# A change to a kernel

A Trainium2 kernel in Tile for eight cores. Each change is traced through the code before it is run; then its result is given, and at the end why.

## The inputs

From the reference program:

~~~python
D_MODEL = 1024
BATCH = 1
SEQ = 512
DEPTH = 1
SSM_HEADS = 16
SSM_HEAD_DIM = 64
SSM_D_INNER = SSM_HEADS * SSM_HEAD_DIM
SSM_GROUPS = 2
SSM_STATE = 128
SSM_CONV_DIM = SSM_D_INNER + 2 * SSM_GROUPS * SSM_STATE
GDN_HEADS = 8
GDN_HEAD_K = 128
GDN_HEAD_V = 128
GDN_K_DIM = GDN_HEADS * GDN_HEAD_K
GDN_V_DIM = GDN_HEADS * GDN_HEAD_V
GDN_QKV_DIM = 2 * GDN_K_DIM + GDN_V_DIM
CONV_K = 4
CHUNK = 64
FFN_HIDDEN = -(-8 * D_MODEL // (3 * 256)) * 256
EPS = 1e-6
IN_SPLIT_SIZES = (SSM_D_INNER, SSM_CONV_DIM, SSM_HEADS,
                  GDN_QKV_DIM, GDN_V_DIM, GDN_HEADS, GDN_HEADS,
                  D_MODEL, D_MODEL)
IN_DIM = sum(IN_SPLIT_SIZES)
IN_SPLIT_IDX = tuple(int(i) for i in np.cumsum(IN_SPLIT_SIZES)[:-1])
kernel_name = "hybrid_ssd_gdn_gated_merge_block"
_first_inputs = setup_float32
_narrow_inputs = setup_float32
~~~

The reference program's inputs, by name, type and shape, before any split over the cores:

~~~text
x: bfloat16 [1, 512, 1024]
norm_mix_w: bfloat16 [1, 1024]
w_in: bfloat16 [1, 1024, 8736]
ssm_conv_w: bfloat16 [1, 4, 1536]
ssm_conv_b: bfloat16 [1, 1536]
ssm_dt_bias: bfloat16 [1, 16]
ssm_a_log: bfloat16 [1, 16]
ssm_d: bfloat16 [1, 16]
ssm_norm_w: bfloat16 [1, 1024]
gdn_conv_w: bfloat16 [1, 4, 3072]
gdn_a_log: bfloat16 [1, 8]
gdn_dt_bias: bfloat16 [1, 8]
gdn_norm_w: bfloat16 [1, 128]
w_proj_ssm: bfloat16 [1, 1024, 1024]
w_proj_gdn: bfloat16 [1, 1024, 1024]
w_out: bfloat16 [1, 1024, 1024]
norm_ffn_w: bfloat16 [1, 1024]
w_ffn_in: bfloat16 [1, 1024, 5632]
w_ffn_down: bfloat16 [1, 2816, 1024]
final_norm_w: bfloat16 [1024]
~~~

## The kernel

This version passes the check below. Parts that the changes do not touch are left out, as marked.

~~~python
from concourse import mybir, bass
from concourse.alu_op_type import AluOpType as A
from concourse.replica_groups import PhysicalAddress, get_dma_mask_from_physical, logical_to_physical_core_id
F = mybir.ActivationFunctionType
BF = mybir.dt.bfloat16
F32 = mybir.dt.float32
SYNC = mybir.DependencyInfo(mybir.DependencyClass.Sync, mybir.DependencyReason.DATA)
NOSYNC = mybir.DependencyInfo(mybir.DependencyClass.NoSync, mybir.DependencyReason.SCHED_ONLY)
C_ZS, C_XS, C_B, C_C, C_DT = 0, 1024, 2048, 2304, 2560
C_Q, C_K, C_V = 2576, 3600, 4624
C_ZG, C_A, C_BETA = 5648, 6672, 6680
C_GS, C_GG = 6688, 7712
EPS = 1e-6
def input_shard_spec():
    ax = ("core_a", "core_b", "hbm")
    return {
        "ssm_dt_bias": (None, ax),
        "ssm_a_log": (None, ax),
        "ssm_d": (None, ax),
        "gdn_a_log": (None, ax),
        "gdn_dt_bias": (None, ax),
    }
def kernel(tc, ins, outs):
    nc = tc.nc
    V, S, PE, G = nc.vector, nc.scalar, nc.tensor, nc.gpsimd
    pid = nc.partition_id()
    grp = pid // 4
    out = outs[0]
    def nosync(after, before):
        tc.add_manual_dep(after.ins, before.ins.name, NOSYNC, reason="act table phase")
    with tc.sbuf_pool(name="sb", bufs=1) as sb, tc.psum_pool(name="ps", bufs=1) as ps:
        _n = [0]
        def T(shape, dt=BF, name=None, tag=None, bufs=1):
            _n[0] += 1
            if tag:
                return sb.tile(shape, dt, name=name or f"t{_n[0]}", tag=tag, bufs=bufs)
            return sb.tile(shape, dt, name=name or f"t{_n[0]}")
        def TB(shape, dt=BF, name=None):
            return T(shape, dt, name, tag="two_k", bufs=24)
        def TT(shape=(128, 512), dt=BF):
            return T(list(shape), dt, tag="tmp", bufs=5)
        def P(tag, shape, dt=F32, bufs=2):
            _n[0] += 1
            return ps.tile(shape, dt, name=f"p{_n[0]}", tag=tag, bufs=bufs)
        gsR, ggR = T([128, 8, 64], name="gsR"), T([128, 8, 64], name="ggR")
        ysR, ygR = T([128, 8, 64], name="ysR"), T([128, 8, 64], name="ygR")
        x2A, x2B = T([128, 4, 8, 64], name="x2A"), T([128, 4, 8, 64], name="x2B")
        rall = T([128, 8, 64], F32, name="rall")
        HS = [128, 128, 96]
        actR = [T([HS[t], 8, 64], name=f"actR{t}") for t in range(3)]
        shared = [t[:] for t in (gsR, ggR, ysR, ygR, x2A, x2B, rall, *actR)]
        with tc.collective(replica_groups=[list(range(8))], shared_outs=shared, sems=12) as cc:
            def a2a(dst, src, sem):
                inc = cc.remote_dma_broadcast_einops(dst[:], src[:], remote_sem=cc.sems[sem], rearrange="R p S f -> S p R f")
                cc.wait_inc(cc.sems[sem], inc, acquire=[dst[:]])
            def ag(dst, src, sem, pat):
                inc = cc.remote_dma_broadcast_einops(dst[:], src[:], remote_sem=cc.sems[sem], repeat=pat)
                cc.wait_inc(cc.sems[sem], inc, acquire=[dst[:]])
            ident = T([128, 128], name="ident")
            ones = T([128, 128], name="ones")
            V.memset(ones[:], 1.0)
            G.affine_select(out=ident[:], in_=ones[:], pattern=[[1, 128]], compare_op=A.is_equal, fill=0.0,
                            base=0, channel_multiplier=-1)
            epsc = T([128, 2], F32, name="epsc")
            V.memset(epsc[:, 0:1], EPS)
            V.memset(epsc[:, 1:2], 128.0 * EPS * EPS)
            half = T([128, 4], F32, name="half")
# ... lines 68 to 73 left out
            grow = T([4, 3, 128], name="grow")
            nc.scalar.dma_start(out=grow[:], in_=ins["gdn_conv_w"][0].rearrange("t (b c) -> t b c", b=3)[:, :, bass.ds(pid * 128, 128)])
            win = ins["w_in"][0].rearrange("(k p) c -> p k c", p=128)
            w = {}
            def wload(nm, off):
                w[nm] = TB([128, 8, 128], name="w_" + nm)
                nc.sync.dma_start(out=w[nm][:], in_=win[:, :, bass.ds(off, 128)])
            wab = T([128, 8, 4], name="wab")
            nc.sync.dma_start(out=wab[:, :, 0:2], in_=win[:, :, bass.ds(pid * 2 + C_DT, 2)])
            nc.sync.dma_start(out=wab[:, :, 2:3], in_=win[:, :, bass.ds(pid + C_A, 1)])
            nc.sync.dma_start(out=wab[:, :, 3:4], in_=win[:, :, bass.ds(pid + C_BETA, 1)])
            wload("k", pid * 128 + C_K)
            bias4 = T([128, 3], name="bias4")
            alog = T([128, 3], name="alog")
            dcol = T([128, 1], name="dcol")
            nc.sync.dma_start(out=bias4[:, 0:2], in_=ins["ssm_dt_bias"][0:1, :].to_broadcast([128, 2]))
            nc.sync.dma_start(out=bias4[:, 2:3], in_=ins["gdn_dt_bias"][0:1, :].to_broadcast([128, 1]))
            nc.sync.dma_start(out=alog[:, 0:2], in_=ins["ssm_a_log"][0:1, :].to_broadcast([128, 2]))
            nc.sync.dma_start(out=alog[:, 2:3], in_=ins["gdn_a_log"][0:1, :].to_broadcast([128, 1]))
            wload("q", pid * 128 + C_Q)
            wload("v", pid * 128 + C_V)
            srow = T([5, 3, 128], name="srow")
            scw, scb = ins["ssm_conv_w"][0], ins["ssm_conv_b"]
            for i, off in enumerate((pid * 128, grp * 128 + 1024, grp * 128 + 1280)):
                G.dma_start(out=srow[0:4, i, :], in_=scw[:, bass.ds(off, 128)])
                G.dma_start(out=srow[4:5, i, :], in_=scb[:, bass.ds(off, 128)])
            wload("xs", pid * 128 + C_XS)
            wload("B", grp * 128 + C_B)
            wload("C", grp * 128 + C_C)
            wload("zs", pid * 128 + C_ZS)
            wload("zg", pid * 128 + C_ZG)
            lrow = T([17, 128], name="lrow")
            nc.sync.dma_start(out=lrow[0:8], in_=ins["norm_ffn_w"][0].rearrange("(k p) -> k p", p=128))
            nc.sync.dma_start(out=lrow[8:16], in_=ins["ssm_norm_w"][0].rearrange("(k p) -> k p", p=128))
            nc.sync.dma_start(out=lrow[16:17], in_=ins["gdn_norm_w"][:, :])
            wload("gs", pid * 128 + C_GS)
            nc.sync.dma_start(out=dcol[0:64, :], in_=ins["ssm_d"][:, 0:1].to_broadcast([64, 1]))
            nc.sync.dma_start(out=dcol[64:128, :], in_=ins["ssm_d"][:, 1:2].to_broadcast([64, 1]))
            wload("gg", pid * 128 + C_GG)
            xo = TB([128, 1024], name="xo")
            nc.sync.dma_start(out=xo[0:64], in_=ins["x"][0, bass.ds(pid * 64, 64), :])
            fwb = T([128, 512], name="fwb")
            for h in range(2):
                nc.sync.dma_start(out=fwb[h * 64:(h + 1) * 64, :],
                                  in_=ins["final_norm_w"][h * 512:(h + 1) * 512].unsqueeze(0).to_broadcast([64, 512]))
            bulk = []
            def bload(**kw):
                d = nc.sync.dma_start(**kw)
                if len(bulk) >= 4:
                    tc.add_manual_dep(d.ins, bulk[-4].ins.name, SYNC, reason="bound the queue ahead of the exchanges")
                bulk.append(d)
                return d
            wps, wpg, wo = (T([128, 8, 1024], name=n) for n in ("wps", "wpg", "wo"))
            for t, key in ((wps, "w_proj_ssm"), (wpg, "w_proj_gdn"), (wo, "w_out")):
                src = ins[key][0].rearrange("(k p) c -> p k c", p=128)
                for k in range(8):
                    bload(out=t[:, k], in_=src[:, k])
            wf = T([128, 8, 2, 352], name="wf")
            fsrc = ins["w_ffn_in"][0].rearrange("(k p) c -> p k c", p=128)
            for k in range(0, 8, 4):
                bload(out=wf[:, k:k + 4, 0, :], in_=fsrc[:, k:k + 4, bass.ds(pid * 352, 352)])
                bload(out=wf[:, k:k + 4, 1, :], in_=fsrc[:, k:k + 4, bass.ds(pid * 352 + 2816, 352)])
            tri = T([128, 128], name="tri")
            G.affine_select(out=tri[:], in_=ones[:], pattern=[[1, 128]], compare_op=A.is_ge, fill=0.0,
# ... lines 138 to 143 left out
            for l in range(7):
# ... lines 145 to 152 left out
                G.affine_select(out=m[:], in_=m[:], pattern=[[2 * b, nb], [0, 2 * b]], compare_op=A.is_ge, fill=0.0,
                                base=b - 1, channel_multiplier=-1)
                lmask.append(m)
            Pb, M = [None], [None]
            for l in range(1, 7):
                MP = TB([128, 2, 4, 128], name=f"MP{l}")
                G.memset(MP[:, 1], 0.0)
                Pb.append(MP[:, 1])
                M.append(MP[:, 0])
            ub = [T([128, 515], name=f"u{i}") for i in range(2)]
            for t in ub:
                V.memset(t[:, 0:3], 0.0)
            S.preload_act_table_set("natural_log_exp_and_others")
            def nv(i):
                return i.rearrange("p a b -> p (a b)")
            ss = T([128, 5], F32, name="ss")
# ... lines 169 to 173 left out
            CW = {"q": 8, "k": 12, "v": 16, "xs": 20, "B": 26, "C": 32}
            diag = {}
            def mkdiag(nm, eng):
                diag[nm] = T([128, 4, 128], name="dg_" + nm)
                for j in range(4):
                    cw = cols[:, CW[nm] + j:CW[nm] + j + 1]
                    if eng is V:
                        V.tensor_scalar(diag[nm][:, j, :], in0=ident[:], scalar1=cw, scalar2=None, op0=A.mult)
                    else:
                        G.tensor_scalar(diag[nm][:, j, :], in0=ident[:], scalar1=cw, scalar2=1.0, op0=A.mult, op1=A.mult)
            def sqA(src, o):
                S.activation(junkA[:, 0:src.shape[1]], src, F.Square, accum_out=o)
            def sqV(src, o):
                V.scalar_tensor_tensor(junkV[:, 0:src.shape[1]], in0=src, scalar=1.0, in1=src, op0=A.mult, op1=A.mult, accum_out=o)
            def proj1(pm, nm, k):
                PE.matmul(pm[:], lhsT=w[nm][:, k, :], rhs=hT[:, k, :], start=(k == 0), stop=(k == 7))
            ENG = mybir.EngineType
# ... lines 191 to 209 left out
                def hproj(k):
                    proj1(pmk, "k", k)
                    for c in range(4):
                        PE.matmul(pab[:, c, :], lhsT=hT[:, k, c * 128:(c + 1) * 128], rhs=wab[:, k, :],
                                  start=(k == 0 and c == 0), stop=(k == 7), skip_group_check=True)
# ... lines 215 to 232 left out
            def fill(n=1):
                for _ in range(n):
                    if fillq:
                        fillq.pop(0)()
            st = {}
            def f_proj(nm, post):
                def f(k):
                    if k == 0:
                        st[nm] = P("mm", [128, 512])
                    proj1(st[nm], nm, k)
                    if k == 7 and post is not None:
                        post(st[nm])
                return [lambda k=k: f(k) for k in range(8)]
            def f_conv(i, nm, post):
                def f(j):
                    if j == 0:
                        st["c" + nm] = P("ms", [128, 512])
                    PE.matmul(st["c" + nm][:], lhsT=diag[nm][:, j, :], rhs=ub[i][:, j:j + 512], start=(j == 0), stop=(j == 3))
                    if j == 3:
                        post(st["c" + nm])
                return [lambda j=j: f(j) for j in range(4)]
            def ucopy(i, pm, eng):
                (S.copy if eng is S else V.tensor_copy)(ub[i][:, 3:515], pm[:])
            u4 = T([128, 4, 4], F32)
# ... lines 257 to 267 left out
            def xact(*a, **kw):
                i = S.activation(*a, **kw)
                nosync(i, pxt)
                explist.append(i)
                return i
# ... lines 273 to 284 left out
            KQ = T([128, 2, 512], name="KQ")
            def tsilu(dst, pcv):
                th = T([128, 512], F32, tag="f2k", bufs=2)
                xact(th[:], pcv[:], F.Tanh, scale=0.5)
                V.scalar_tensor_tensor(dst, in0=th[:], scalar=1.0, in1=pcv[:], op0=A.add, op1=A.mult)
# ... lines 290 to 297 left out
            EG, E = [None] * 2, [None] * 3
            def rows(h, tag):
                pr = P(tag, [128, 4, 128])
                for c in range(4):
                    PE.matmul(pr[:, c, :], lhsT=ghi[:, h, c:c + 1].to_broadcast([128, 128]), rhs=tri[:], start=(c == 0), stop=False,
                              skip_group_check=True)
                    PE.matmul(pr[:, c, :], lhsT=glo[:, h, c:c + 1].to_broadcast([128, 128]), rhs=tri[:], start=False, stop=True,
                              skip_group_check=True)
                return pr
            def decay(h, pr):
                PE.matmul(pr[:], lhsT=ident[:], rhs=neg[:].unsqueeze(1).to_broadcast([128, 4, 128]), start=False, stop=True,
                          skip_group_check=True)
                E[h] = T([128, 4, 128], name=f"E{h}")
                for c in range(4):
                    xact(E[h][:, c, :], pr[:, c, :], F.Exp, bias=ngc[:, h * 4 + c:h * 4 + c + 1])
# ... lines 313 to 322 left out
            mp1 = []
            def silu(o, i, **kw):
                if pls[0] is None:
                    pls[0] = S.preload_act_table_set("silu_and_others")
                    for a in explist + mp1:
                        nosync(pls[0], a)
                a = S.activation(o, i, F.Silu, **kw)
                nosync(a, pls[0])
                silus.append(a)
                return a
# ... lines 333 to 358 left out
            def b4(t):
                return t[:].unsqueeze(1).to_broadcast([128, 4, 128])
            M[0] = TT((128, 4, 128))
            V.tensor_tensor(M[0][:], AKk[:], b4(lmask[0]), op=A.mult)
            UT = TB([128, 2, 4, 128], name="UT")
# ... lines 364 to 373 left out
            def egs(h, tag):
                pr = rows(h, tag)
                EG[h] = T([128, 512], name=f"EG{h}")
                xact(EG[h][:], nv(pr[:]), F.Exp)
                return pr
# ... lines 379 to 383 left out
            TAG = ("cA", "cB")
# ... lines 385 to 392 left out
            VK = T([128, 4, 2, 128], name="VK")
# ... lines 394 to 416 left out
            zgi = []
            def zgpost(pm):
                silu(zg[:], pm[:])
                zgi.append(G.tensor_scalar(zg[:], in0=zg[:], scalar1=cols[:, 54:55], scalar2=1.0, op0=A.mult, op1=A.mult))
# ... lines 421 to 428 left out
            def ev(ap3, b, odd):
                return ap3.rearrange("p c (n h r) -> p c n h r", h=2, r=b)[:, :, :, odd, :]
            for l in range(1, 7):
# ... lines 432 to 484 left out
                if l == 2:
                    pqn = P("ms", [128, 4, 128], BF)
                    for c in (1, 2, 3):
                        PE.transpose(pqn[:, c, :], KQ[:, 1, c * 128:(c + 1) * 128], ident[:])
                    S.copy(qn[:, 1:4], pqn[:, 1:4])
                fill(4)
            pxn = P("ms", [128, 4, 2, 64], BF)
            for c in range(4):
                PE.transpose(nv(pxn[:, c]), xsT[:, c * 128:(c + 1) * 128], ident[:])
            xdt, xdec = T([128, 4, 2, 64], name="xdt"), T([128, 4, 2, 64], name="xdec")
            last_sb = V.tensor_tensor(xdt[:], pxn[:], sp3[:, :, 0:2].unsqueeze(3).to_broadcast([128, 4, 2, 64]), op=A.mult)
            last_pool = G.tensor_tensor(xdec[:], xdt[:], ex3[:, 1, 0:8].rearrange("p (h c) -> p c h", h=2).unsqueeze(3).to_broadcast([128, 4, 2, 64]),
                            op=A.mult)
            pvn = P("ms", [128, 4, 128], BF)
            for c in range(4):
                PE.transpose(pvn[:, c, :], vT[:, c * 128:(c + 1) * 128], ident[:])
            for c in range(4):
                V.tensor_scalar(VK[:, c, 0, :], in0=pvn[:, c, :], scalar1=sqs[:, c:c + 1], scalar2=None, op0=A.mult)
            fill(3)
            XW = T([128, 4, 2, 128], name="XW")
            for hf in range(2):
# ... lines 506 to 508 left out
                if hf == 0:
                    S.copy(XW[:, 0:2], px[:])
                else:
                    V.tensor_copy(XW[:, 2:4], px[:])
            fill(3)
            pst = P("ms", [128, 3, 128])
            for c in range(3):
                PE.matmul(pst[:, c, :], lhsT=Bn[:, c, :], rhs=nv(xdec[:, c]), start=True, stop=True)
            Sm = [None] * 4
            Sm[1] = T([128, 2, 64], name="Sm1")
            S.copy(nv(Sm[1][:]), pst[:, 0, :])
            for c in (1, 2):
                Sm[c + 1] = T([128, 2, 64], name=f"Sm{c + 1}")
                for h in range(2):
                    V.scalar_tensor_tensor(Sm[c + 1][:, h, :], in0=Sm[c][:, h, :], scalar=ex3[:, 2, h * 4 + c:h * 4 + c + 1],
                                           in1=pst[:, c, h * 64:(h + 1) * 64], op0=A.mult, op1=A.add)
            Sg = [None] + [T([128, 128], name=f"Sg{c}") for c in range(1, 4)]
            Ph = T([128, 2, 128], name="Ph")
            pS = P("cA", [128, 128])
            pPh = P("cB", [128, 2, 128])
            PE.matmul(pS[:], lhsT=kd[:, 0], rhs=XW[:, 0, 0], start=True, stop=True)
            for c in (1, 2):
                PE.matmul(pPh[:, c - 1], lhsT=XW[:, c, 1], rhs=kd[:, c], start=True, stop=True)
            S.copy(Sg[1][:], pS[:])
            for c in (1, 2):
                V.scalar_tensor_tensor(Ph[:, c - 1], in0=ident[:], scalar=ex3[:, 2, 8 + c:9 + c], in1=pPh[:, c - 1],
                                       op0=A.mult, op1=A.add)
            pZ = P("cB", [128, 3, 128])
            for c in (1, 2, 3):
                PE.matmul(pZ[:, c - 1], lhsT=XW[:, c, 1], rhs=AKq[:, c], start=True, stop=False)
                PE.matmul(pZ[:, c - 1], lhsT=qn[:, c], rhs=dgq[:, c], start=False, stop=True)
            Z = T([128, 3, 128], name="Z")
            S.copy(Z[:], pZ[:])
            fill(2)
            for c in (1, 2):
                pS_ = P("cA", [128, 128])
                PE.matmul(pS_[:], lhsT=kd[:, c], rhs=XW[:, c, 0], start=True, stop=False)
                PE.matmul(pS_[:], lhsT=Ph[:, c - 1], rhs=Sg[c][:], start=False, stop=True)
                S.copy(Sg[c + 1][:], pS_[:])
                fill(2)
            py = P("ms", [128, 4, 128])
            for c in range(4):
                for h in range(2):
                    o = py[h * 64:(h + 1) * 64, c, :]
                    PE.matmul(o, lhsT=xdt[:, c, h, :], rhs=Mh[h][:, c, :], start=True, stop=(c == 0))
                    if c:
                        PE.matmul(o, lhsT=Sm[c][:, h, :], rhs=Cg[h][:, c * 128:(c + 1) * 128], start=False, stop=True)
            ysum = TT()
            dcf = T([128, 1], F32)
            nosync(V.tensor_copy(dcf[:], dcol[:]), last_sb)
            V.scalar_tensor_tensor(ysum[:], in0=xsT[:], scalar=dcf[:], in1=nv(py[:]), op0=A.mult, op1=A.add)
            ys = T([128, 8, 64], name="ys")
            V.tensor_tensor(nv(ys[:]), ysum[:], zs[:], op=A.mult)
            a2a(ysR, ys, 0)
            po = P("cB", [128, 4, 128])
            for c in range(4):
                PE.matmul(po[:, c, :], lhsT=XW[:, c, 0], rhs=AKq[:, c], start=True, stop=(c == 0))
                if c:
                    PE.matmul(po[:, c, :], lhsT=Sg[c][:], rhs=Z[:, c - 1], start=False, stop=True)
            osq = TT()
            S.activation(osq[:], nv(po[:]), F.Square, scale=0.5)
            pn = P("cA", [128, 512])
            sd128 = T([128, 128], name="sd128")
            V.tensor_scalar(sd128[:], in0=ones[:], scalar1=0.064 * 0.064, scalar2=None, op0=A.mult)
            PE.matmul(pn[:], lhsT=sd128[:], rhs=qsq[:], start=True, stop=False)
            while fillq:
                fill(1)
            PE.matmul(pn[:], lhsT=ones[:], rhs=osq[:], start=False, stop=True)
            man.__exit__(None, None, None)
            pl = S.preload_act_table_set("natural_log_exp_and_others")
            for a in silus:
                nosync(pl, a)
            def lact(*a, **kw):
                i = S.activation(*a, **kw)
                nosync(i, pl)
                return i
            e1s = {}
            def gate_mm(nm):
                for f in f_proj(nm, None):
                    f()
            def gate_clamp(nm):
                e1s[nm] = T([128, 512], F32, tag="f2k", bufs=2)
                V.tensor_scalar(e1s[nm][:], in0=st[nm][:], scalar1=-80.0, scalar2=None, op0=A.max)
            def gate_act(nm, dst, sem):
                e1 = e1s[nm]
                lact(e1[:], e1[:], F.Exp, scale=-1.0)
                lact(e1[:], e1[:], F.Ln, bias=1.0)
                sg = T([128, 8, 64], name="sg_" + nm)
                lact(nv(sg[:]), e1[:], F.Exp, scale=-1.0)
                a2a(dst, sg, sem)
            with tc.manual_schedule(engines={ENG.PE, ENG.DVE, ENG.Activation}):
                lno = T([128, 512], F32, tag="f2k", bufs=2)
                lact(lno[:], pn[:], F.Ln, scale=1.0 / 128, bias=epsc[:, 1:2])
                Rg = T([128, 512], name="Rg")
                lact(Rg[:], lno[:], F.Exp, scale=-0.5)
                gate_mm("gs")
                gate_clamp("gs")
                sq = TT((128, 8, 64))
                V.tensor_tensor(sq[:], ysR[:], ysR[:], op=A.mult)
                psn = P("ms", [128, 2, 64])
                for g in range(2):
                    for r in range(4):
                        PE.matmul(psn[:, g, :], lhsT=ones[:], rhs=sq[:, g * 4 + r, :], start=(r == 0), stop=(r == 3))
                lns = T([128, 2, 64], F32)
                i_ = S.activation(lns[:], psn[:], F.Ln, scale=1.0 / 512, bias=epsc[:, 0:1])
                nosync(i_, pl)
                rs = T([128, 2, 64])
                S.activation(rs[:], lns[:], F.Exp, scale=-0.5)
                ysw = TT((128, 8, 64))
                sn0 = 46
                V.tensor_tensor(ysw[:], ysR[:], cols[:, sn0:sn0 + 8].unsqueeze(2).to_broadcast([128, 8, 64]), op=A.mult)
                yt = TT()
                V.scalar_tensor_tensor(yt[:], in0=nv(po[:]), scalar=0.5, in1=Rg[:], op0=A.mult, op1=A.mult)
                yg = T([128, 8, 64], name="yg")
                V.tensor_tensor(nv(yg[:]), yt[:], zg[:], op=A.mult)
                a2a(ygR, yg, 3)
                ysn = T([128, 2, 4, 64])
                V.tensor_tensor(ysn[:], ysw[:].rearrange("p (g r) f -> p g r f", g=2),
                                rs[:].unsqueeze(2).to_broadcast([128, 2, 4, 64]), op=A.mult)
                gate_act("gs", gsR, 1)
                gate_mm("gg")
                gate_clamp("gg")
                gate_act("gg", ggR, 2)
            pair = T([128, 128], F32, name="pair")
            nosync(V.tensor_copy(pair[:], ident[:]), last_sb)
            V.tensor_copy(pair[0:64, 64:128], ident[0:64, 0:64])
            V.tensor_copy(pair[64:128, 0:64], ident[64:128, 64:128])
            for k in range(8):
                wi = G.tensor_scalar(wf[:, k].rearrange("p a b -> p (a b)"), in0=wf[:, k].rearrange("p a b -> p (a b)"),
                                scalar1=cols[:, 38 + k:39 + k], scalar2=1.0, op0=A.mult, op1=A.mult)
                nosync(wi, zgi[0])
            pxo = P("ms", [128, 8, 64], BF)
            for k in range(8):
                PE.transpose(pxo[:, k, :], xo[0:64, k * 128:(k + 1) * 128], ident[0:64, 0:64])
            xoT = T([128, 8, 64], name="xoT")
            V.tensor_copy(xoT[:], pxo[:])
            first = []
            def tproj(wt, rhs, hf, tag):
                pm = P(tag, [128, 4, 64])
                for m in range(4):
                    for k in range(8):
                        mm = hf * 4 + m
                        first.append(PE.matmul(pm[:, m, :], lhsT=wt[:, k, mm * 128:(mm + 1) * 128], rhs=rhs(k), start=(k == 0), stop=(k == 7)))
                return pm
            wd = [[None] * 8 for _ in range(3)]
            dsrc = ins["w_ffn_down"][0].rearrange("(r h) c -> h r c", h=352)
            def wdload(i, gate=None):
                t, r = i // 8, i % 8
                wd[t][r] = TB([128, 1024], name=f"wd{t}_{r}")
                d = bload(out=wd[t][r][0:HS[t]], in_=dsrc[t * 128:t * 128 + HS[t], r])
                if gate is not None:
                    tc.add_manual_dep(d.ins, gate.ins.name, SYNC, reason="bulk load after the exchange")
            for i in range(8):
                wdload(i)
            m1, m2, mg = TT((128, 8, 64)), TT((128, 8, 64)), T([128, 8, 64], name="mg")
            for hf in range(2):
                hs = slice(hf * 4, hf * 4 + 4)
                pS_ = tproj(wps, lambda k: ysn[:, k // 4, k % 4, :], hf, "mm")
                V.tensor_tensor(m1[:, hs], pS_[:], gsR[:, hs], op=A.mult)
            for hf in range(2):
                hs = slice(hf * 4, hf * 4 + 4)
                pG_ = tproj(wpg, lambda k: ygR[:, k, :], hf, "mm")
                V.tensor_tensor(m2[:, hs], pG_[:], ggR[:, hs], op=A.mult)
                if hf == 0:
                    for i in range(8, 13):
                        wdload(i, first[64])
                V.tensor_tensor(mg[:, hs], m1[:, hs], m2[:, hs], op=A.add)
            x2b = [T([128, 4, 64], name=f"x2b{i}") for i in range(2)]
            sq2 = TT((128, 8, 64))
            for hf in range(2):
                pm = P("cA" if hf == 0 else "cB", [128, 4, 64])
                for k0 in (0, 4):
                    for m in range(4):
                        mm = hf * 4 + m
                        for k in range(k0, k0 + 4):
                            PE.matmul(pm[:, m, :], lhsT=wo[:, k, mm * 128:(mm + 1) * 128], rhs=mg[:, k, :],
                                      start=(k == 0 and m == 0), stop=(k == 7), skip_group_check=True)
                V.tensor_tensor(x2b[hf][:], pm[:], xoT[:, hf * 4:hf * 4 + 4, :], op=A.add)
                V.tensor_tensor(sq2[:, hf * 4:hf * 4 + 4, :], x2b[hf][:], x2b[hf][:], op=A.mult)
                ag((x2A, x2B)[hf], x2b[hf], 4 + hf, "R p k f -> S p k R f")
            pr2 = P("ms", [128, 64])
            for k in range(8):
                pr2i = PE.matmul(pr2[:], lhsT=ones[:], rhs=sq2[:, k, :], start=(k == 0), stop=(k == 7))
            ln2, rr = T([128, 64], F32), T([128, 64], F32, name="rr")
            i_ = S.activation(ln2[:], pr2[:], F.Ln, scale=1.0 / 1024, bias=epsc[:, 0:1])
            nosync(i_, pl)
            e2 = S.activation(rr[:], ln2[:], F.Exp, scale=-0.5)
            ag(rall, rr, 6, "R p f -> S p R f")
            rf = rall[:].rearrange("p r f -> p (r f)")
            pwk = P("cA", [128, 512])
            for i in range(6):
                wk = PE.matmul(pwk[:], lhsT=wo[:, 0, 0:128], rhs=wo[:, 0, 0:512], start=True, stop=True)
                nosync(wk, pr2i)
            pl2 = S.preload_act_table(F.Silu)
            nosync(pl2, e2)
            def xk(k):
                t = x2A if k < 4 else x2B
                return t[:, k % 4].rearrange("p r f -> p (r f)")
            fl = []
            x2i = None
            for t in range(3):
                n = HS[t]
                pgu = []
                for gu in range(2):
                    pm = P("mm" if gu == 0 else "ms", [128, 512])
                    for k in range(8):
                        x2i_ = PE.matmul(pm[0:n, :], lhsT=wf[:, k, gu, t * 128:t * 128 + n], rhs=xk(k), start=(k == 0), stop=(k == 7))
                    pgu.append(pm)
                    if x2i is None:
                        x2i = x2i_
                        for i in range(13, 24):
                            wdload(i, x2i)
                gr = T([128, 512], F32, tag="f2k", bufs=2)
                V.tensor_tensor(gr[0:n], pgu[0][0:n], rf[0:n], op=A.mult)
                sg = TT()
                i_ = S.activation(sg[0:n], gr[0:n], F.Silu)
                nosync(i_, pl2)
                fl.append(i_)
                sr = TT()
                V.tensor_tensor(sr[0:n], sg[0:n], rf[0:n], op=A.mult)
                act_ = TT((128, 8, 64))
                act = act_[0:n]
                V.tensor_tensor(act.rearrange("p a b -> p (a b)"), pgu[1][0:n], sr[0:n], op=A.mult)
                a2a(actR[t], act_[0:n], 7 + t)
            pd = P("cA", [128, 512])
            for hf in range(2):
                o = pd[hf * 64:(hf + 1) * 64]
                for m in range(4):
                    PE.matmul(o[:, m * 128:(m + 1) * 128], lhsT=x2b[hf][:, m, :], rhs=ident[:], start=(m == 0), stop=False,
                              skip_group_check=True)
            for t in range(3):
                for r in range(8):
                    for hf in range(2):
                        PE.matmul(pd[hf * 64:(hf + 1) * 64], lhsT=actR[t][:, r, :], rhs=wd[t][r][0:HS[t], hf * 512:(hf + 1) * 512],
                                  start=False, stop=(t == 2 and r == 7), skip_group_check=True)
            pl3 = S.preload_act_table_set("natural_log_exp_and_others")
            for a in fl:
                nosync(pl3, a)
            jk = TT()
            sf = T([128, 1], F32)
            i_ = S.activation(jk[:], pd[:], F.Square, accum_out=sf[:])
            nosync(i_, pl3)
            pf = P("ms", [128, 1])
            PE.matmul(pf[:], lhsT=pair[:], rhs=sf[:], start=True, stop=True)
            lf, rfin = T([128, 1], F32), T([128, 1], F32)
            S.activation(lf[:], pf[:], F.Ln, scale=1.0 / 1024, bias=epsc[:, 0:1])
            S.activation(rfin[:], lf[:], F.Exp, scale=-0.5)
            of = [T([128, 256], name=f"of{i}") for i in range(2)]
            land = [t[:].rearrange("p k r f -> p (k r f)").rearrange("p (r c) -> p r c", r=8) for t in (x2A, x2B)]
            ov = out[0].rearrange("(r t) f -> t r f", t=64)
            for i in range(2):
                cs = slice(i * 256, (i + 1) * 256)
                V.scalar_tensor_tensor(of[i][:], in0=pd[:, cs], scalar=rfin[:], in1=fwb[:, cs], op0=A.mult, op1=A.mult)
            for arm in tc.SwitchCoreId([mybir.EngineType.Pool], n=128):
                rank = arm.logical % 8
                base = arm.logical - rank
                phys0 = logical_to_physical_core_id(base)
                to = PhysicalAddress.from_phys(phys0, node_id=arm.node_id_4)
                for i in range(2):
                    cc.remote_dma(land[i][:, rank], of[i][:], remote_sem=cc.sems[10 + i], pid=to.pnc, routing_id=to.rid,
                                  dma_engine_mask=get_dma_mask_from_physical(arm.pa.phys % 128, phys0))
                if rank == 0:
                    total = sum(get_dma_mask_from_physical(logical_to_physical_core_id(base + r), phys0).bit_count() for r in range(8))
                    for i, t in enumerate((x2A, x2B)):
                        cc.wait_inc(cc.sems[10 + i], total, acquire=[t[:]])
            for i in range(2):
                for hf in range(2):
                    (nc.sync if hf == 0 else nc.scalar).dma_start(
                        out=ov[:, :, hf * 512 + i * 256:hf * 512 + (i + 1) * 256], in_=land[i][hf * 64:(hf + 1) * 64])
~~~

## The check

Each version is built for the chip and then run in the instruction-level simulator with its race detector on. The run must end, and the outputs must be finite and agree with the reference within bounds. A version can fail by a data race, a semaphore race, a deadlock, NaN or inf, wrong values, a read of memory that it has not written, or a refusal by the build. The simulator fills memory that was never written with NaN and refuses most reads of bytes that still belong to an earlier tile. Tile gives a tile its slot at its first write; tiles of one tag take their slots in the order in which the code first writes them, while other ready work may be reordered; a deadlock over slots is found when the kernel is built.

## Change 1, to the kernel above

~~~diff
--- before.py
+++ after.py
@@ -44,12 +44,13 @@
             return ps.tile(shape, dt, name=f"p{_n[0]}", tag=tag, bufs=bufs)
         gsR, ggR = T([128, 8, 64], name="gsR"), T([128, 8, 64], name="ggR")
         ysR, ygR = T([128, 8, 64], name="ysR"), T([128, 8, 64], name="ygR")
-        x2A, x2B = T([128, 4, 8, 64], name="x2A"), T([128, 4, 8, 64], name="x2B")
-        rall = T([128, 8, 64], F32, name="rall")
+        x2q = [T([128, 2, 8, 64], name=f"x2q{i}") for i in range(4)]
+        land = [T([128, 8, 256], name=f"land{i}") for i in range(2)]
+        rall = T([128, 8, 64], name="rall")
         HS = [128, 128, 96]
         actR = [T([HS[t], 8, 64], name=f"actR{t}") for t in range(3)]
-        shared = [t[:] for t in (gsR, ggR, ysR, ygR, x2A, x2B, rall, *actR)]
-        with tc.collective(replica_groups=[list(range(8))], shared_outs=shared, sems=12) as cc:
+        shared = [t[:] for t in (gsR, ggR, ysR, ygR, *x2q, *land, rall, *actR)]
+        with tc.collective(replica_groups=[list(range(8))], shared_outs=shared, sems=14) as cc:
             def a2a(dst, src, sem):
                 inc = cc.remote_dma_broadcast_einops(dst[:], src[:], remote_sem=cc.sems[sem], rearrange="R p S f -> S p R f")
                 cc.wait_inc(cc.sems[sem], inc, acquire=[dst[:]])
@@ -596,13 +597,27 @@
                 sg = T([128, 8, 64], name="sg_" + nm)
                 lact(nv(sg[:]), e1[:], F.Exp, scale=-1.0)
                 a2a(dst, sg, sem)
+            def gate_act1(nm):
+                lact(e1s[nm][:], e1s[nm][:], F.Exp, scale=-1.0)
+            def gate_act2(nm, dst, sem):
+                e1 = e1s[nm]
+                lact(e1[:], e1[:], F.Ln, bias=1.0)
+                sg = T([128, 8, 64], name="sg_" + nm)
+                lact(nv(sg[:]), e1[:], F.Exp, scale=-1.0)
+                a2a(dst, sg, sem)
             with tc.manual_schedule(engines={ENG.PE, ENG.DVE, ENG.Activation}):
+                gate_mm("gs")
+                gate_clamp("gs")
+                gate_act1("gs")
                 lno = T([128, 512], F32, tag="f2k", bufs=2)
                 lact(lno[:], pn[:], F.Ln, scale=1.0 / 128, bias=epsc[:, 1:2])
                 Rg = T([128, 512], name="Rg")
                 lact(Rg[:], lno[:], F.Exp, scale=-0.5)
-                gate_mm("gs")
-                gate_clamp("gs")
+                gate_act2("gs", gsR, 1)
+                gate_mm("gg")
+                sn0 = 46
+                ysw = TT((128, 8, 64))
+                G.tensor_tensor(ysw[:], ysR[:], cols[:, sn0:sn0 + 8].unsqueeze(2).to_broadcast([128, 8, 64]), op=A.mult)
                 sq = TT((128, 8, 64))
                 V.tensor_tensor(sq[:], ysR[:], ysR[:], op=A.mult)
                 psn = P("ms", [128, 2, 64])
@@ -614,9 +629,6 @@
                 nosync(i_, pl)
                 rs = T([128, 2, 64])
                 S.activation(rs[:], lns[:], F.Exp, scale=-0.5)
-                ysw = TT((128, 8, 64))
-                sn0 = 46
-                V.tensor_tensor(ysw[:], ysR[:], cols[:, sn0:sn0 + 8].unsqueeze(2).to_broadcast([128, 8, 64]), op=A.mult)
                 yt = TT()
                 V.scalar_tensor_tensor(yt[:], in0=nv(po[:]), scalar=0.5, in1=Rg[:], op0=A.mult, op1=A.mult)
                 yg = T([128, 8, 64], name="yg")
@@ -625,10 +637,9 @@
                 ysn = T([128, 2, 4, 64])
                 V.tensor_tensor(ysn[:], ysw[:].rearrange("p (g r) f -> p g r f", g=2),
                                 rs[:].unsqueeze(2).to_broadcast([128, 2, 4, 64]), op=A.mult)
-                gate_act("gs", gsR, 1)
-                gate_mm("gg")
                 gate_clamp("gg")
-                gate_act("gg", ggR, 2)
+                gate_act1("gg")
+                gate_act2("gg", ggR, 2)
             pair = T([128, 128], F32, name="pair")
             nosync(V.tensor_copy(pair[:], ident[:]), last_sb)
             V.tensor_copy(pair[0:64, 64:128], ident[0:64, 0:64])
@@ -673,27 +684,32 @@
                     for i in range(8, 13):
                         wdload(i, first[64])
                 V.tensor_tensor(mg[:, hs], m1[:, hs], m2[:, hs], op=A.add)
-            x2b = [T([128, 4, 64], name=f"x2b{i}") for i in range(2)]
+            x2b = [T([128, 2, 64], name=f"x2b{i}") for i in range(4)]
             sq2 = TT((128, 8, 64))
+            pms = [P("cA", [128, 4, 64]), P("cB", [128, 4, 64])]
+            def wout(hf, m, ks):
+                mm = hf * 4 + m
+                for k in ks:
+                    PE.matmul(pms[hf][:, m, :], lhsT=wo[:, k, mm * 128:(mm + 1) * 128], rhs=mg[:, k, :],
+                              start=(k == 0 and m == 0), stop=(k == 7), skip_group_check=True)
             for hf in range(2):
-                pm = P("cA" if hf == 0 else "cB", [128, 4, 64])
-                for k0 in (0, 4):
-                    for m in range(4):
-                        mm = hf * 4 + m
-                        for k in range(k0, k0 + 4):
-                            PE.matmul(pm[:, m, :], lhsT=wo[:, k, mm * 128:(mm + 1) * 128], rhs=mg[:, k, :],
-                                      start=(k == 0 and m == 0), stop=(k == 7), skip_group_check=True)
-                V.tensor_tensor(x2b[hf][:], pm[:], xoT[:, hf * 4:hf * 4 + 4, :], op=A.add)
-                V.tensor_tensor(sq2[:, hf * 4:hf * 4 + 4, :], x2b[hf][:], x2b[hf][:], op=A.mult)
-                ag((x2A, x2B)[hf], x2b[hf], 4 + hf, "R p k f -> S p k R f")
+                for m in range(4):
+                    wout(hf, m, range(4))
+            for q in range(4):
+                hf, m0 = q // 2, q % 2 * 2
+                for m in (m0, m0 + 1):
+                    wout(hf, m, range(4, 8))
+                V.tensor_tensor(x2b[q][:], pms[hf][:, m0:m0 + 2, :], xoT[:, q * 2:q * 2 + 2, :], op=A.add)
+                ag(x2q[q], x2b[q], 4 + q, "R p k f -> S p k R f")
+                V.tensor_tensor(sq2[:, q * 2:q * 2 + 2, :], x2b[q][:], x2b[q][:], op=A.mult)
             pr2 = P("ms", [128, 64])
             for k in range(8):
                 pr2i = PE.matmul(pr2[:], lhsT=ones[:], rhs=sq2[:, k, :], start=(k == 0), stop=(k == 7))
-            ln2, rr = T([128, 64], F32), T([128, 64], F32, name="rr")
+            ln2, rr = T([128, 64], F32), T([128, 64], name="rr")
             i_ = S.activation(ln2[:], pr2[:], F.Ln, scale=1.0 / 1024, bias=epsc[:, 0:1])
             nosync(i_, pl)
             e2 = S.activation(rr[:], ln2[:], F.Exp, scale=-0.5)
-            ag(rall, rr, 6, "R p f -> S p R f")
+            ag(rall, rr, 8, "R p f -> S p R f")
             rf = rall[:].rearrange("p r f -> p (r f)")
             pwk = P("cA", [128, 512])
             for i in range(6):
@@ -702,45 +718,73 @@
             pl2 = S.preload_act_table(F.Silu)
             nosync(pl2, e2)
             def xk(k):
-                t = x2A if k < 4 else x2B
-                return t[:, k % 4].rearrange("p r f -> p (r f)")
+                return x2q[k // 2][:, k % 2].rearrange("p r f -> p (r f)")
             fl = []
-            x2i = None
-            for t in range(3):
-                n = HS[t]
-                pgu = []
-                for gu in range(2):
-                    pm = P("mm" if gu == 0 else "ms", [128, 512])
-                    for k in range(8):
-                        x2i_ = PE.matmul(pm[0:n, :], lhsT=wf[:, k, gu, t * 128:t * 128 + n], rhs=xk(k), start=(k == 0), stop=(k == 7))
-                    pgu.append(pm)
-                    if x2i is None:
-                        x2i = x2i_
-                        for i in range(13, 24):
-                            wdload(i, x2i)
-                gr = T([128, 512], F32, tag="f2k", bufs=2)
-                V.tensor_tensor(gr[0:n], pgu[0][0:n], rf[0:n], op=A.mult)
-                sg = TT()
-                i_ = S.activation(sg[0:n], gr[0:n], F.Silu)
+            rf2 = T([128, 256], name="rf2")
+            acts = [T([HS[t], 8, 64], name=f"act{t}") for t in range(3)]
+            def silu(dst, src):
+                i_ = S.activation(dst, src, F.Silu)
                 nosync(i_, pl2)
                 fl.append(i_)
-                sr = TT()
-                V.tensor_tensor(sr[0:n], sg[0:n], rf[0:n], op=A.mult)
-                act_ = TT((128, 8, 64))
-                act = act_[0:n]
-                V.tensor_tensor(act.rearrange("p a b -> p (a b)"), pgu[1][0:n], sr[0:n], op=A.mult)
-                a2a(actR[t], act_[0:n], 7 + t)
+            pts = {t: (P("mm", [128, 512]), P("ms", [128, 512])) for t in (0,)}
+            for q in range(4):
+                for gu in range(2):
+                    for k in (q * 2, q * 2 + 1):
+                        x2i = PE.matmul(pts[0][gu][:], lhsT=wf[:, k, gu, 0:128], rhs=xk(k), start=(k == 0), stop=(k == 7))
+                if q == 1:
+                    for i in range(13, 24):
+                        wdload(i, x2i)
+            for t in (0, 2, 1):
+                av = acts[t][:].rearrange("p a b -> p (a b)")
+                if t == 2:
+                    pc, pq = P("mm", [128, 512]), P("ms", [128, 256])
+                    for k in range(8):
+                        PE.matmul(pc[:], lhsT=wf[:, k, :, 256:320], rhs=xk(k), start=(k == 0), stop=(k == 7))
+                    for k in range(8):
+                        for hf in range(2):
+                            PE.matmul(pq[hf * 64:(hf + 1) * 64], lhsT=wf[:, k, :, 320:352], rhs=xk(k)[:, hf * 256:(hf + 1) * 256],
+                                      start=(k == 0), stop=(k == 7), skip_group_check=True)
+                    for hf in range(2):
+                        V.tensor_copy(rf2[hf * 64:(hf + 1) * 64], rf[hf * 64:(hf + 1) * 64, hf * 256:(hf + 1) * 256])
+                    gr = T([128, 512], F32, tag="f2k", bufs=2)
+                    sg, sr = TT(), TT()
+                    V.tensor_tensor(gr[0:64], pc[0:64], rf[0:64], op=A.mult)
+                    silu(sg[64:128], gr[0:64])
+                    V.tensor_tensor(sr[64:128], sg[64:128], rf[64:128], op=A.mult)
+                    V.tensor_tensor(av[0:64], pc[64:128], sr[64:128], op=A.mult)
+                    g2 = T([128, 256], F32, name="g2")
+                    s2, r2 = T([128, 256], name="s2"), T([128, 256], name="r2")
+                    for hf in range(2):
+                        a, b = hf * 64, hf * 64 + 32
+                        V.tensor_tensor(g2[a:a + 32], pq[a:a + 32], rf2[a:a + 32], op=A.mult)
+                        silu(s2[b:b + 32], g2[a:a + 32])
+                        V.tensor_tensor(r2[b:b + 32], s2[b:b + 32], rf2[b:b + 32], op=A.mult)
+                        V.tensor_tensor(av[64:96, hf * 256:(hf + 1) * 256], pq[b:b + 32], r2[b:b + 32], op=A.mult)
+                else:
+                    if t not in pts:
+                        pts[t] = P("mm", [128, 512]), P("ms", [128, 512])
+                        for gu in range(2):
+                            for k in range(8):
+                                PE.matmul(pts[t][gu][:], lhsT=wf[:, k, gu, t * 128:(t + 1) * 128], rhs=xk(k), start=(k == 0), stop=(k == 7))
+                    pg_, pu_ = pts[t]
+                    gr = T([128, 512], F32, tag="f2k", bufs=2)
+                    V.tensor_tensor(gr[:], pg_[:], rf[:], op=A.mult)
+                    sg, sr = TT(), TT()
+                    silu(sg[:], gr[:])
+                    V.tensor_tensor(sr[:], sg[:], rf[:], op=A.mult)
+                    V.tensor_tensor(av, pu_[:], sr[:], op=A.mult)
+                a2a(actR[t], acts[t], 9 + t)
             pd = P("cA", [128, 512])
             for hf in range(2):
                 o = pd[hf * 64:(hf + 1) * 64]
                 for m in range(4):
-                    PE.matmul(o[:, m * 128:(m + 1) * 128], lhsT=x2b[hf][:, m, :], rhs=ident[:], start=(m == 0), stop=False,
+                    PE.matmul(o[:, m * 128:(m + 1) * 128], lhsT=x2b[hf * 2 + m // 2][:, m % 2, :], rhs=ident[:], start=(m == 0), stop=False,
                               skip_group_check=True)
-            for t in range(3):
+            for t in (0, 2, 1):
                 for r in range(8):
                     for hf in range(2):
                         PE.matmul(pd[hf * 64:(hf + 1) * 64], lhsT=actR[t][:, r, :], rhs=wd[t][r][0:HS[t], hf * 512:(hf + 1) * 512],
-                                  start=False, stop=(t == 2 and r == 7), skip_group_check=True)
+                                  start=False, stop=(t == 1 and r == 7), skip_group_check=True)
             pl3 = S.preload_act_table_set("natural_log_exp_and_others")
             for a in fl:
                 nosync(pl3, a)
@@ -754,7 +798,6 @@
             S.activation(lf[:], pf[:], F.Ln, scale=1.0 / 1024, bias=epsc[:, 0:1])
             S.activation(rfin[:], lf[:], F.Exp, scale=-0.5)
             of = [T([128, 256], name=f"of{i}") for i in range(2)]
-            land = [t[:].rearrange("p k r f -> p (k r f)").rearrange("p (r c) -> p r c", r=8) for t in (x2A, x2B)]
             ov = out[0].rearrange("(r t) f -> t r f", t=64)
             for i in range(2):
                 cs = slice(i * 256, (i + 1) * 256)
@@ -765,12 +808,12 @@
                 phys0 = logical_to_physical_core_id(base)
                 to = PhysicalAddress.from_phys(phys0, node_id=arm.node_id_4)
                 for i in range(2):
-                    cc.remote_dma(land[i][:, rank], of[i][:], remote_sem=cc.sems[10 + i], pid=to.pnc, routing_id=to.rid,
+                    cc.remote_dma(land[i][:, rank], of[i][:], remote_sem=cc.sems[12 + i], pid=to.pnc, routing_id=to.rid,
                                   dma_engine_mask=get_dma_mask_from_physical(arm.pa.phys % 128, phys0))
                 if rank == 0:
                     total = sum(get_dma_mask_from_physical(logical_to_physical_core_id(base + r), phys0).bit_count() for r in range(8))
-                    for i, t in enumerate((x2A, x2B)):
-                        cc.wait_inc(cc.sems[10 + i], total, acquire=[t[:]])
+                    for i, t in enumerate(land):
+                        cc.wait_inc(cc.sems[12 + i], total, acquire=[t[:]])
             for i in range(2):
                 for hf in range(2):
                     (nc.sync if hf == 0 else nc.scalar).dma_start(
~~~

### Trace

1. Hunks in order.
- x2A/x2B become four x2q tiles [128,2,8,64]. Two separate `land` tiles [128,8,256] are added. rall goes from F32 to BF, and sems from 12 to 14.
- gate_act is split into gate_act1 and gate_act2. The gs gate moves ahead of lno, and ysw moves to Pool ahead of sq (tags f2k, tmp, mm).
- x2b becomes four quarters. w_out runs k 0..3 for all m, then k 4..7 per quarter, in one cA bank and one cB bank. ag uses sems 4..7, and rall uses 8.
- FFN: tile 0 is interleaved by quarter, tile 2 is packed into pc/pq, and the order is 0, 2, 1. `acts` tiles are new, with exchange sems 9..11.
- pd reads the new x2b, and its last stop moves to t == 1.
- The final gather lands in `land` on sems 12 and 13. The view over x2A/x2B is removed.

2. Semaphores: do any two uses share one? The a2a calls use 0 (ys), 3 (yg), 1 (gs) and 2 (gg). The quarters use 4+q = 4..7, rall uses 8, and 9+t gives 9, 10, 11. The gather uses 12+i = 12, 13. That is fourteen distinct indices, 0..13, with sems=14. No sharing.

3. f2k with two slots: can the gate order jam? First writes go e1s gs, lno, e1s gg. `gate_clamp("gg")` comes after gate_act2("gs") and the Rg Exp, so both earlier tiles have had their last reads by then. On mm, st["gs"] is read by its clamp before gg's matmuls, and two slots exist. With the clamp at -80, Exp reaches at most about 5.5e34, finite in F32.

4. ysw on Pool: `G.tensor_tensor(ysw[:], ysR[:], cols[:, sn0:sn0 + 8]...)`. The operands ysR and cols are SBUF tiles; cols[:, 54:55] already feeds a Pool op. ysR is acquired by the sem-0 wait before it in the code, and that send needs only ys. The manual schedule names PE, DVE and Activation, so Pool is placed by Tile, and DVE's ysn read of ysw carries a Tile dependency. On tmp, the first writes are ysw, sq, yt; osq was consumed by the pn matmul. No cycle shows.

5. Does w_out in one bank lose partial sums? For hf = 0: m=0,k=0 has start and clears the bank's bits. m=1..3 at k=0 find clear bits and overwrite; k=1..3 add. Then hf=1 does the same in the cB bank. At q=0, m=0,1 take k=4..7 without start, and then DVE reads pms[0][:,0:2] while PE next wants columns 2:4 of that bank. The Trainium skill says that two engines in one bank and quadrant collide even at disjoint columns. Tile's bank-level tracking within the tensor serialises the pair. At q=3, m=2,3 of pms[1] finish and are read. The read does not alter the bits, as the skill states only TensorE changes them. Values hold.

6. Quarter indexing: q=3 reads xoT[:,6:8] and writes sq2[:,6:8]. xk(7) is x2q[3][:,1]. In pd, hf=1, m=3 reads x2b[3][:,1], which is block 7. All agree with the old blocks.

7. Packed tile 2: `wf[:, k, :, 256:320]` gives 2 by 64 = 128 columns, so pc rows 0..63 are gate and 64..127 are up. `wf[:, k, :, 320:352]` gives 64 columns, and pq rows hf*64 start at 0 and 64. The two starts clear different quadrants, so neither clears the other's bits. Whether the builder takes a two-dimensional stationary free pattern is not decided by a printed line; the hardware operand form has several free steps.

8. Tile 2 elementwise: gr[0:64] is written, then silu writes sg[64:128], and sr[64:128] reads sg and rf, both from 64. av[0:64] reads PSUM 64.. and sr 64.., with one PSUM input. For hf=1, a=64 and b=96: g2[64:96], s2[96:128], r2[96:128], av[64:96, 256:512]. rf2 rows 64..127 are copied from rf columns 256..511 first. Two SBUF inputs always start in the same quadrant. Rows 0..63 are features 256..319 and rows 64..95 are 320..351, as wd's third tile of 96 rows expects.

9. Names and precision: the inner `silu` rebinds the earlier one, but zgpost runs out of fillq, drained before this line. rall in BF rounds one factor, used twice; a few parts in a thousand on the FFN branch only. mm and ms at two slots each take pts[0], pc/pq, pts[1] in turn. pd's stop at t==1, r==7 is the last in the order 0, 2, 1.

10. Space: land adds 8192 bytes per partition, acts 3072, rf2/g2/s2/r2 2560, less 1152 for rall and rr, so about 12.4 KiB. The total cannot be formed because allocations are left out.

11. Who writes `land` before it is read? The writer is `cc.remote_dma(land[i][:, rank], of[i][:], ..., pid=to.pnc, ...)`, where `to` comes from `base`, logical rank 0. Rank 0 sends to itself in slot 0, rank 3 into rank 0's slot 3, rank 7 into slot 7. So all eight slots exist on rank 0 only. `if rank == 0:` guards the wait, with the count summed over eight senders.

12. Which cores read it? The last loop, `(nc.sync if hf == 0 else nc.scalar).dma_start(out=ov..., in_=land[i][hf * 64:(hf + 1) * 64])`, stands outside the SwitchCoreId arms. Every core therefore executes four reads covering both land tiles. Before the change, land was a view of x2A/x2B, which the two gathers filled on every core, so ranks 1..7 stored finite bytes of no use. Now no printed line writes land on ranks 1..7: x2q takes the gathers, and no memset touches land. Listing it in `shared_outs` is a declaration, with no data written by a printed line. Those reads meet unwritten SBUF, NaN in the simulator.

13. Weighing: arithmetic, banks, semaphores and slots close. Step 12 leaves a read of unwritten memory on seven cores, on every schedule. The doubt is whether the check looks at those cores' reads and outputs, since only rank 0's result carries values, along with the unseen space total. The forecast is a failure by an unwritten read at the closing stores.

Verdict before the run: it reads memory that it has not written, or goes out of bounds (chance of passing: 42 in 100).

### Result

The version was refused by the build.

~~~text
AssertionError: matmul: the stationary operand (lhsT) lowers to [[5632, 128], [352, 2], [1, 64]], which must be a [K, M] pattern with exactly one free dimension (got 3 dims including the partition dim); slice or rearrange lhsT so its free dims merge (the compiler back end: "RHS AP can only have one free dimension")
~~~

## Trying a fix

The message refuses a stationary operand [[5632, 128], [352, 2], [1, 64]]. The row step is 8 * 2 * 352 = 5632, and the other two dims are gate/up at step 352 and 64 columns. That is `lhsT=wf[:, k, :, 256:320]`, new in the change. The two halves lie 352 elements apart, so they cannot merge, and `lhsT` takes one free dimension. `wf[:, k, :, 320:352]` has the same slip with 32 columns. Step 7 left this point undecided. A repair can place each packed gate/up pair side by side. Storing `wf` in packed order at its loads does so without more SBUF or matmuls, and without an output of its own at partition 96. The loads, the scaling and every `lhsT` over `wf` follow the new order.

~~~diff
--- before.py
+++ after.py
@@ -130,9 +130,9 @@
                 for k in range(8):
                     bload(out=t[:, k], in_=src[:, k])
-            wf = T([128, 8, 2, 352], name="wf")
+            wf = T([128, 8, 704], name="wf")
             fsrc = ins["w_ffn_in"][0].rearrange("(k p) c -> p k c", p=128)
             for k in range(0, 8, 4):
-                bload(out=wf[:, k:k + 4, 0, :], in_=fsrc[:, k:k + 4, bass.ds(pid * 352, 352)])
-                bload(out=wf[:, k:k + 4, 1, :], in_=fsrc[:, k:k + 4, bass.ds(pid * 352 + 2816, 352)])
+                for wo_, ws_, wn_ in ((0, 0, 256), (256, 2816, 256), (512, 256, 64), (576, 3072, 64), (640, 320, 32), (672, 3136, 32)):
+                    bload(out=wf[:, k:k + 4, wo_:wo_ + wn_], in_=fsrc[:, k:k + 4, bass.ds(pid * 352 + ws_, wn_)])
             tri = T([128, 128], name="tri")
             G.affine_select(out=tri[:], in_=ones[:], pattern=[[1, 128]], compare_op=A.is_ge, fill=0.0,
@@ -646,5 +646,5 @@
             V.tensor_copy(pair[64:128, 0:64], ident[64:128, 64:128])
             for k in range(8):
-                wi = G.tensor_scalar(wf[:, k].rearrange("p a b -> p (a b)"), in0=wf[:, k].rearrange("p a b -> p (a b)"),
+                wi = G.tensor_scalar(wf[:, k, :], in0=wf[:, k, :],
                                 scalar1=cols[:, 38 + k:39 + k], scalar2=1.0, op0=A.mult, op1=A.mult)
                 nosync(wi, zgi[0])
@@ -731,5 +731,5 @@
                 for gu in range(2):
                     for k in (q * 2, q * 2 + 1):
-                        x2i = PE.matmul(pts[0][gu][:], lhsT=wf[:, k, gu, 0:128], rhs=xk(k), start=(k == 0), stop=(k == 7))
+                        x2i = PE.matmul(pts[0][gu][:], lhsT=wf[:, k, gu * 256:gu * 256 + 128], rhs=xk(k), start=(k == 0), stop=(k == 7))
                 if q == 1:
                     for i in range(13, 24):
@@ -740,8 +740,8 @@
                     pc, pq = P("mm", [128, 512]), P("ms", [128, 256])
                     for k in range(8):
-                        PE.matmul(pc[:], lhsT=wf[:, k, :, 256:320], rhs=xk(k), start=(k == 0), stop=(k == 7))
+                        PE.matmul(pc[:], lhsT=wf[:, k, 512:640], rhs=xk(k), start=(k == 0), stop=(k == 7))
                     for k in range(8):
                         for hf in range(2):
-                            PE.matmul(pq[hf * 64:(hf + 1) * 64], lhsT=wf[:, k, :, 320:352], rhs=xk(k)[:, hf * 256:(hf + 1) * 256],
+                            PE.matmul(pq[hf * 64:(hf + 1) * 64], lhsT=wf[:, k, 640:704], rhs=xk(k)[:, hf * 256:(hf + 1) * 256],
                                       start=(k == 0), stop=(k == 7), skip_group_check=True)
                     for hf in range(2):
@@ -766,5 +766,5 @@
                         for gu in range(2):
                             for k in range(8):
-                                PE.matmul(pts[t][gu][:], lhsT=wf[:, k, gu, t * 128:(t + 1) * 128], rhs=xk(k), start=(k == 0), stop=(k == 7))
+                                PE.matmul(pts[t][gu][:], lhsT=wf[:, k, gu * 256 + t * 128:gu * 256 + (t + 1) * 128], rhs=xk(k), start=(k == 0), stop=(k == 7))
                     pg_, pu_ = pts[t]
                     gr = T([128, 512], F32, tag="f2k", bufs=2)
~~~

Every stationary slice of `wf` is now one contiguous run of 128 or 64 columns, and the row stays 704 elements, so no space is added. Loads of `wf` grow from four to twelve in the bounded chain. The build stopped before the rest was seen: the SBUF total with the new tiles, and the closing stores that read `land` on ranks 1 to 7, where no printed line writes it. That second fault is about as likely as a pass. Chance of passing: 45 in 100.

The patched version was refused by the build.

~~~text
ValueError: Not enough space for pool "sb" with 214.6875 kb per partition, max_allocated=0 in MemoryType.SB. There was 207.8740234375 kb per partition left
Pool allocated at kernel.py:31
~~~

### A second try, on top of the first

The first fault is gone: no `lhsT` is refused any more, and a space fault that it hid now shows. Pool "sb" wants 214.6875 kb per partition and 207.8740234375 kb are left, so 6.8134765625 kb are missing. The first patch added none: a row of `wf` stays 704 elements. The change added 12.4 kb by step 10, and the largest part is `land`: two tiles of 8 * 256 two-byte elements, 8 kb. Before it, `land` was a view of the gather buffers. A repair has to free 6.82 kb. Viewing `land` over the four `x2q` tiles frees 8 and also gives ranks 1 to 7 written bytes for the closing stores of step 12. Each `x2q` tile holds 8 * 128 elements, so sends and stores go in quarters and each semaphore counts two sends per rank.

~~~diff
--- before.py
+++ after.py
@@ -46,9 +46,8 @@
         ysR, ygR = T([128, 8, 64], name="ysR"), T([128, 8, 64], name="ygR")
         x2q = [T([128, 2, 8, 64], name=f"x2q{i}") for i in range(4)]
-        land = [T([128, 8, 256], name=f"land{i}") for i in range(2)]
         rall = T([128, 8, 64], name="rall")
         HS = [128, 128, 96]
         actR = [T([HS[t], 8, 64], name=f"actR{t}") for t in range(3)]
-        shared = [t[:] for t in (gsR, ggR, ysR, ygR, *x2q, *land, rall, *actR)]
+        shared = [t[:] for t in (gsR, ggR, ysR, ygR, *x2q, rall, *actR)]
         with tc.collective(replica_groups=[list(range(8))], shared_outs=shared, sems=14) as cc:
             def a2a(dst, src, sem):
@@ -799,4 +798,5 @@
             S.activation(rfin[:], lf[:], F.Exp, scale=-0.5)
             of = [T([128, 256], name=f"of{i}") for i in range(2)]
+            land = [t[:].rearrange("p k r f -> p (k r f)").rearrange("p (r c) -> p r c", r=8) for t in x2q]
             ov = out[0].rearrange("(r t) f -> t r f", t=64)
             for i in range(2):
@@ -808,13 +808,13 @@
                 phys0 = logical_to_physical_core_id(base)
                 to = PhysicalAddress.from_phys(phys0, node_id=arm.node_id_4)
-                for i in range(2):
-                    cc.remote_dma(land[i][:, rank], of[i][:], remote_sem=cc.sems[12 + i], pid=to.pnc, routing_id=to.rid,
+                for j in range(4):
+                    cc.remote_dma(land[j][:, rank], of[j // 2][:, j % 2 * 128:(j % 2 + 1) * 128], remote_sem=cc.sems[12 + j // 2], pid=to.pnc, routing_id=to.rid,
                                   dma_engine_mask=get_dma_mask_from_physical(arm.pa.phys % 128, phys0))
                 if rank == 0:
                     total = sum(get_dma_mask_from_physical(logical_to_physical_core_id(base + r), phys0).bit_count() for r in range(8))
-                    for i, t in enumerate(land):
-                        cc.wait_inc(cc.sems[12 + i], total, acquire=[t[:]])
-            for i in range(2):
+                    for i in range(2):
+                        cc.wait_inc(cc.sems[12 + i], 2 * total, acquire=[t[:] for t in x2q[i * 2:i * 2 + 2]])
+            for j in range(4):
                 for hf in range(2):
                     (nc.sync if hf == 0 else nc.scalar).dma_start(
-                        out=ov[:, :, hf * 512 + i * 256:hf * 512 + (i + 1) * 256], in_=land[i][hf * 64:(hf + 1) * 64])
+                        out=ov[:, :, hf * 512 + j * 128:hf * 512 + (j + 1) * 128], in_=land[j][hf * 64:(hf + 1) * 64])
~~~

The pool falls to 206.6875 kb, under the 207.874 left. Reusing `x2q` is ordered: a sender's `of` needs every `actR` part of rank 0, and each part follows the FFN matmuls that read `x2q` there. Ranks 1 to 7 store gathered bytes. New risks are the doubled count on two semaphores, an acquire over two tiles, and whatever the build had not reached, such as slots of the FFN order or races in its half-partition operands. Chance of passing: 70 in 100.

The patched version passed the check.

The run confirms that both refusals are gone and that the checked outputs agree with the reference; the patched version was not run on a chip. The patch cures both faults. It gives up the separate `land` tiles, takes twelve loads of `wf` where four stood, and makes the final gather in four sends per core where two stood. It also closes the gap of step 12, which no run tested alone, so whether that gap would have failed is not known.

## Why change 1 failed

The message gives the rule: a stationary operand is a [K, M] pattern with exactly one free dimension. Here the two free dimensions would merge if the outer step were the inner step times the inner count; the outer step is 352 and that product is 64. Before the change each matmul over `wf` took one `gu` and one run of columns, so the question never arose.

The second fault is one of space. In a pool with `bufs=1`, every tile that has its own name, no shared tag and no `offset=` takes its own bytes, and the build refuses the pool when the sum exceeds what is left. Before the change the final gather borrowed the bytes of `x2A` and `x2B`, whose matmul reads were over by then, and took none of its own.

On a chip. The build refuses this version, so no program exists and nothing reaches a chip.

The trace in hindsight. Step 7 visited the exact place, asked whether a two-dimensional stationary pattern is accepted, and left it, leaning on the hardware's several free steps. The unchanged matmuls pointed towards one free run: `wt[:, k, mm * 128:(mm + 1) * 128]` and `w[nm][:, k, :]`. They do not prove the limit, which the message states, but a form that no unchanged matmul used should have counted as a risk of a refusal by the build. Step 13 left it out of its weighing, and so it forecast the wrong failure.

Step 10 added up the growth correctly and rightly said that the total could not be formed. The growth alone was a reason to ask whether new tiles for `land` were needed. Steps 11 and 12 read correctly that `land` is filled on rank 0 only while every core reads it. No run reached that state, and the patched version removes it by viewing `land` over `x2q`.

To carry over. When a change slices a packed weight tile across an outer dimension to use as lhsT of a matmul without `perf_mode=DoubleRow`, write out its step and count pairs and check that the free dimensions merge into one, since there the builder refuses a stationary operand with more. When a change adds tiles of their own, or turns a view into such tiles, add their bytes to the pool.
